# A change to a kernel

A Trainium2 kernel in raw Bass. Each change is traced through the code before it is run; then its result is given, and at the end why.

## The inputs

From the reference program:

~~~python
D_MODEL = 1024
BATCH = 1
SEQ = 512
DEPTH = 1
D_MIX = D_MODEL
N_MIXERS = 4
GROUP_W = D_MIX // N_MIXERS
HEAD_DIM = 64
N_HEADS_G = GROUP_W // HEAD_DIM
SSD_STATE = 128
SSD_CONV = 4
SSD_CHUNK = 128
RWKV_DECAY_LORA = 32
RWKV_A_LORA = 32
RWKV_GATE_LORA = 64
RWKV_GN_EPS = 64e-5
GLA_DK = GROUP_W // 2
GLA_HEAD_K = GLA_DK // N_HEADS_G
GLA_GATE_LORA = 16
GLA_GATE_TAU = 16.0
GLA_CHUNK = 64
MLSTM_CONV = 4
MLSTM_CHUNK = 64
N_EXPERTS = 32
TOP_K = 4
D_EXPERT = D_MODEL
SWIGLU_LIMIT = 7.0
SWIGLU_ALPHA = 1.702
EXPERT_BLOCK = 128
PLE_DIM = 256
DEEPNORM_ALPHA = (2 * DEPTH) ** 0.25
DEEPNORM_BETA = (8 * DEPTH) ** -0.25
LN_EPS = 1e-5
NORM_EPS = 1e-5
SSD_SPLITS = (GROUP_W, GROUP_W, SSD_STATE, SSD_STATE, N_HEADS_G)
RWKV_SPLITS = (GROUP_W, GROUP_W, GROUP_W, RWKV_DECAY_LORA, RWKV_A_LORA, RWKV_GATE_LORA)
GLA_SPLITS = (GLA_DK, GLA_DK, GROUP_W, GLA_GATE_LORA, GROUP_W)
MLSTM_SPLITS = (GROUP_W, GROUP_W, GROUP_W, N_HEADS_G, N_HEADS_G, GROUP_W)
DEPTH_2 = 2
def setup_inputs(seed=0):
    out = dict(first_inputs(seed))
    for name, value in second_inputs(seed + 1).items():
        if name != "x":
            out[name + "_2"] = value
    return out
def setup_inputs(seed=0):
    import zlib
    import numpy as np
    out = dict(_drawn_inputs(seed))
    spreads = {}
    factors = {'mlstm_i_b': 8.0,
     'da_lambda_2': 3.295,
     'da_norm_g_2': 21.443,
     'hg_lb_fwd_2': 8.0,
     'hg_lb_bwd_2': 8.0,
     'hg_norm_g_2': 29.585,
     'conv_b_2': 6.618,
     'mem_2': 3.163,
     'w_mem_kv_2': 3.192}
    for name, (base, spread) in spreads.items():
        noise = np.random.default_rng([zlib.crc32(name.encode()), seed]).standard_normal(out[name].shape)
        drawn = base * np.exp(spread * noise) if base else spread * noise
        out[name] = __import__('jax').numpy.asarray(drawn.astype(out[name].dtype))
    for name, factor in factors.items():
        out[name] = (out[name] * factor).astype(out[name].dtype)
    return out
~~~

## The kernel

This version passes the check below. Parts that the changes do not touch are left out, as marked.

~~~python
from contextlib import ExitStack, contextmanager
import numpy as np
import concourse.bass as bass
from concourse import mybir
F32 = mybir.dt.float32
I32 = mybir.dt.int32
F32R = mybir.dt.float32r
ALU = mybir.AluOpType
ACT = mybir.ActivationFunctionType
AX = mybir.AxisListType
P = 128
S = 512
NT = S // P
D = 1024
DT = D // P
H = 4
EXPERTS, TOP_K, FE = 32, 4, 1024
FF = 2816
FT = FF // P
# ... lines 20 to 23 left out
SWIGLU_LIMIT, SWIGLU_ALPHA = 7.0, 1.702
# ... lines 25 to 27 left out
GQ, GK, GV, GOG = 13, 14, 15, 17
# ... lines 29 to 38 left out
CONST_W = _at
# ... lines 40 to 45 left out
FIRST_W = _at
def constants():
    shared, first = np.zeros((P, CONST_W), np.float32), np.zeros((P, FIRST_W), np.float32)
# ... lines 49 to 135 left out
        sems = [ctx.enter_context(nc.semaphore(n)) for n in names]
# ... lines 137 to 143 left out
        sems = [ctx.enter_context(nc.semaphore(n)) for n in names]
# ... lines 145 to 159 left out
class Kit:
    def __init__(self, nc, const, cols):
        self.nc, self.const, self.cols, self.first, self.mu, self.made = nc, const, cols, None, None, 0
    def sb(self, ctx, name, shape, dtype=F32):
        self.made += 1
        return ctx.enter_context(self.nc.sbuf_tensor(f"{name}_{self.made}", shape, dtype))
    def ps(self, ctx, name, shape):
        self.made += 1
        return ctx.enter_context(self.nc.psum_tensor(f"{name}_{self.made}", shape, F32))
    def c(self, name, rows=P, part=None, width=P, base=0):
        held, (o, n) = (self.const, CONST[name]) if name in CONST else (self.first, FIRST[name])
        if part is not None:
            o, n = o + part * width, width
        return held[base:rows, o:o + n]
# ... lines 174 to 197 left out
def project(K, w, n_tiles, kt, high, low, n, out, residual=None, alpha=1.0, ring=4):
# ... lines 199 to 274 left out
def parts_of(K, x, n=S):
    with ExitStack() as ctx:
        high = K.sb(ctx, "x_high", [P, x.shape[1], n], F32R)
        low = K.sb(ctx, "x_low", [P, x.shape[1], n], F32R)
# ... lines 279 to 283 left out
    def __init__(self, K, x, gain, bias, mu, spare, sq, root, sems, high=None, low=None):
        self.K, self.x, self.gain, self.bias, self.mu, self.spare, self.sq = K, x, gain, bias, mu, spare, sq
# ... lines 286 to 295 left out
        nc, K = self.K.nc, self.K
        nc.tensor.matmul(self.spare[:, 0:P], K.c("ones"), K.c("zeros"), start=True, stop=False)
# ... lines 298 to 329 left out
        nc, K, x = self.K.nc, self.K, self.x
# ... lines 331 to 348 left out
def layer_norm(K, x, gain, bias, mean_made=False, out=None):
# ... lines 350 to 354 left out
        spare = K.ps(ctx, "spare", [P, S])
# ... lines 356 to 380 left out
        bank = K.ps(ctx, "bank", [P, 4, NT, P])
# ... lines 382 to 404 left out
def recurrences(K, U, gate_up, g, bonus, x, x_in, y):
    nc = K.nc
    L = [slice(c * P, (c + 1) * P) for c in range(NT)]
    MID = P // 2 - 1
# ... lines 409 to 478 left out
                def turn(n):
                    if n >= 2:
                        pe.wait_ge(v_taken, n - 1)
                    for j in range(NT):
                        mm = nc.tensor.transpose(B[:, 6 + n % 2, L[j]], sources[n][:, L[j]], K.c("ident"))
                    mm.then_inc(turned, 1)
# ... lines 485 to 542 left out
                    nc.tensor.matmul(B[o, h // 2, j * P:S], K.c("ones", P, 0, 64), a, start=(j == 0), stop=(j == NT - 1)).then_inc(m_summed, 1)
# ... lines 544 to 556 left out
                    mm = nc.tensor.matmul(B[0:H, n, :], K.c("ident")[:, r:r + H], U[:, NARROW, :], start=True, stop=True)
# ... lines 558 to 574 left out
                        mm = nc.tensor.transpose(B[:, 0, (q * NT + j) * H:(q * NT + j + 1) * H], rows[:, q, L[j]], K.c("ident", H, 0, H))
# ... lines 576 to 578 left out
                    mm = nc.tensor.transpose(B[:, 1, L[j]], ki[:, L[j]], K.c("ident"))
# ... lines 580 to 930 left out
def opening(K, a, x, y, U, lora, gate_up, g, bonus):
    nc = K.nc
    L = [slice(c * P, (c + 1) * P) for c in range(NT)]
    MID = P // 2 - 1
# ... lines 935 to 938 left out
    with ExitStack() as c1:
        high = K.sb(c1, "x_high", [P, DT, S], F32R)
        low = K.sb(c1, "x_low", [P, DT, S], F32R)
# ... lines 942 to 958 left out
        kk, t1, w, aa = y[:, 0:2, :], y[:, 2:4, :], y[:, 4:6, :], y[:, 6:8, :]
# ... lines 960 to 966 left out
        py, pz, pzt = ([G[:, 2 * f + i, :].rearrange("p (h t) -> p h t", t=P) for i in range(2)] for f in range(3))
# ... lines 968 to 984 left out
        with stage(nc, *names) as (block, *sems):
# ... lines 986 to 1046 left out
                def turn(n):
                    if n < 2:
                        pe.wait_ge(gates, 4)
                        pe.wait_ge(mixed, 7)
                    else:
                        pe.wait_ge(keys_ready, 3)
                        pe.wait_ge(g_taken, 1)
                        if n >= 4:
                            pe.wait_ge(taken_a if n % 2 else taken_v, n // 2 - 1)
                    for j in range(NT):
                        mm = nc.tensor.transpose(G[:, BANK[n], j * P:(j + 1) * P], items[n][0][:, j * P:(j + 1) * P], K.c("ident"))
                    mm.then_inc(turned, 1)
# ... lines 1059 to 1187 left out
                def x_part(k):
                    act.wait_ge(x_in1 if k >= 4 else x_in0, 16)
                    nc.scalar.activation(high[:, k, :], x[:, k, :], ACT.Copy).then_inc(x_high, 1)
# ... lines 1191 to 1210 left out
                def gate(f, t):
                    act.wait_ge(lora_out, f + 1)
                    dst, name = ((w, "rwkv_w0"), (aa, "rwkv_a0"))[f]
                    nc.scalar.activation(dst[:, t, :], G[:, 2 * f + t, :], ACT.Sigmoid, bias=K.col(name, t)).then_inc(gates, 1)
# ... lines 1215 to 1275 left out
            def _(dve):
                step = Own(dve, own)
                def x_part(k):
                    dve.wait_ge(x_high, k + 1)
                    nc.vector.tensor_tensor(low[:, k, :], x[:, k, :], high[:, k, :], ALU.subtract).then_inc(x_low, 1)
# ... lines 1281 to 1295 left out
                def mask(c):
                    dve.wait_ge(paired, c + 1)
                    for odd in (0, 1):
                        last = nc.vector.tensor_tensor(nt[:, c, 2 * odd:2 * odd + 2, :],
# ... lines 1300 to 1313 left out
                def conv(i, back):
                    u, name, t = CONVS[i]
                    turn = U[:, GOG + i % 2, :]
# ... lines 1317 to 1330 left out
                def mask_of(c, q):
# ... lines 1332 to 1334 left out
                    for odd in (0, 1):
                        last = nc.vector.tensor_tensor(pk[c % 2][q][:, 2 * odd:2 * odd + 2, :],
# ... lines 1337 to 1376 left out
                mid, last = runs(b)[:, :, MID:MID + 1], runs(b)[:, :, P - 1:P]
# ... lines 1378 to 1409 left out
                    step.go(nc.vector.tensor_copy(xt[:, c, :, :], spread(K.c("ident"))))
# ... lines 1411 to 1416 left out
                    step.go(nc.vector.tensor_copy(xi[:, c, :, :], spread(K.c("ident"))))
# ... lines 1418 to 1458 left out
def arrival(K, a, x, y, gates, gain, bias):
    nc = K.nc
    with ExitStack() as ctx:
# ... lines 1462 to 1476 left out
        top = K.sb(ctx, "top", [P, NT, 8])
# ... lines 1478 to 1483 left out
        bank = K.ps(ctx, "bank", [P, 2, S])
        mu = K.ps(ctx, "mu", [P, S])
        spare = K.ps(ctx, "spare", [P, S])
        ps = K.ps(ctx, "logit", [P, NT, EXPERTS])
# ... lines 1488 to 1554 left out
                nc.tensor.matmul(ps[:, :, :].rearrange("p j e -> p (j e)"), K.c("ones"), K.c("zeros"), start=True, stop=False)
# ... lines 1556 to 1560 left out
                    mm = nc.tensor.matmul(ps[:, j, :], K.c("ones", 1), rb[0:1, :], start=False, stop=(j == NT - 1))
# ... lines 1562 to 1566 left out
                        mm = nc.tensor.transpose(slots[k % 4][:, j * P:(j + 1) * P], x[:, k, j * P:(j + 1) * P], K.c("ident"))
# ... lines 1568 to 1634 left out
CHUNKS = 12
CW = 2048
SLOTS = P
AHEAD = 2
# ... lines 1639 to 1641 left out
ROWS = S + SLOTS
def dispatch(K, gates, rows, b_down, b_in, pos, gpart, over, spill, w, raw, loaded):
    nc = K.nc
    with ExitStack() as ctx:
# ... lines 1646 to 1659 left out
                            nc.tensor.matmul(place[:, j, :], K.c("ones"), routed[:, i, :], start=(i == 0), stop=False)
                        nc.tensor.matmul(place[:, j, :], K.c("strict"), routed[:, j, :], start=(j == 0), stop=True)
                    for j in range(NT):
                        mm = nc.tensor.matmul(count[:, 0:2], routed[:, j, :], K.c("ones", P, 0, 2), start=(j == 0), stop=(j == NT - 1))
                    mm.then_inc(placed, 1)
                    pe.wait_ge(over_ready, 1)
                    nc.tensor.matmul(number[:, :], few[:, 0:1], K.c("ones", EXPERTS, 0, 2), start=True, stop=True).then_inc(number_ready, 1)
# ... lines 1667 to 1682 left out
                    step.go(nc.vector.tensor_copy(gpart[:, :, :, 3], K.c("ones").rearrange("p (j e) -> p j e", j=NT)))
# ... lines 1684 to 1694 left out
        with ExitStack() as c2:
            bank = K.ps(c2, "bank", [EXPERTS, 2, S])
            with stage(nc, "turned", "row_taken", "stored") as (block, turned, row_taken, stored):
                @block.tensor
                def _(pe):
                    for q, src in enumerate((gates, late)):
                        for j in range(NT):
                            mm = nc.tensor.transpose(bank[:, q, j * P:(j + 1) * P], src[:, j, :], K.c("ident"))
                        mm.then_inc(turned, 1)
                @block.scalar
                def _(act):
                    for q in (0, 1):
                        act.wait_ge(turned, q + 1)
                        nc.scalar.activation(rows[:, q, :], bank[:, q, :], ACT.Copy).then_inc(row_taken, 1)
# ... lines 1709 to 1713 left out
def experts(K, x, gate_rows, b_down, pos, gpart, w, bias, x_rows, y_rows, raw, loaded):
    nc = K.nc
    with ExitStack() as ctx:
        wh = K.sb(ctx, "wh", [P, PARTS, CW], F32R)
        wl = K.sb(ctx, "wl", [P, PARTS, CW], F32R)
        rows = K.sb(ctx, "rows", [P, D])
# ... lines 1720 to 1750 stand in the diff
                expert(0, 0, True, False)
                with eng.Fori(0, EXPERTS // 2 - 1) as i:
                    expert(i * 2 + 1, 1, False, False)
                    expert(i * 2 + 2, 0, False, False)
                expert(EXPERTS - 1, 1, False, True)
            @block.sync
            def _(sp):
                def expert(e, odd, first, last):
                    for m in range(RAW if first else 0, CHUNKS):
                        sp.wait_ge(w_low, e * CHUNKS + (m - RAW + 1))
                        sp.dma_start(raw[:, m % RAW, :], w[bass.ds(e, 1), m, :, :].rearrange("a p n -> (a p) n")).then_inc(loaded[m % RAW], 16)
                all_experts(sp, expert)
# ... lines 1763 to 1769 stand in the diff
                    pool.indirect_dma_start(rows[:, :], None, x_rows, bass.IndirectOffsetOnAxis(idx[:, odd:odd + 1], 0),
                                            bounds_check=S - 1, oob_is_err=False).then_inc(gathered, 16)
                def expert(e, odd, first, last):
                    if not last:
# ... lines 1774 to 1784 stand in the diff
                pool.sem_inc(returned, 2)
                pool.wait_ge(trash_ready, 3)
                gather(0, 0)
                pool.wait_ge(ones_ready, 4)
                bias_of(0)
                pool.wait_ge(x_low, 2)
                all_experts(pool, expert)
            @block.tensor
            def _(pe):
                def slots(e):
                    pe.wait_ge(sel_ready, e + 1)
                    for j in range(NT):
                        mm = nc.tensor.matmul(pslot[:, 0:4], sel[:, j, :], gpart[:, j, bass.ds(e, 1), :].rearrange("p a b -> p (a b)"),
                                              start=(j == 0), stop=(j == NT - 1))
                    mm.then_inc(slots_ready, 1)
                def turn_x(e, half):
                    if half == 0:
                        pe.wait_ge(gathered, e * 16 + 16)
                    for i in range(4):
                        k = 4 * half + i
# ... lines 1805 to 1834 stand in the diff
                            k = 4 * kh + kk
                            c = slice(kk * 512, (kk + 1) * 512)
                            end = kh == 1 and kk == 3
# ... lines 1838 to 1846 stand in the diff
                            if m in (8, 9):
                                turn_x(e + 1, m - 8)
                down = [pu[:, 0, :], pu[:, 1, :], pd[:, 0, :], pd[:, 1, :]]
                slots(0)
                for i in range(DT):
                    if i >= 4:
                        pe.wait_ge(down_added, i - 3)
                    nc.tensor.matmul(down[i % 4], b_down[:, i * P:(i + 1) * P], gate_rows[:, 0, :], start=True, stop=True).then_inc(down_made, 1)
                turn_x(0, 0)
                turn_x(0, 1)
                pe.wait_ge(ones_ready, 4)
                pe.wait_ge(down_added, DT)
                all_experts(pe, expert)
            @block.scalar
            def _(act):
                def high_part(e, m, first):
                    act.wait_ge(loaded[m % RAW], e * (CHUNKS // RAW * 16) + (16 * (m // RAW) + 16))
                    if not (first and m < PARTS):
                        act.wait_ge(used, e * CHUNKS + (m - PARTS + 1))
                    nc.scalar.activation(wh[:, m % PARTS, :], raw[:, m % RAW, :], ACT.Copy).then_inc(w_high, 1)
                def weighted(e, odd, d):
# ... lines 1868 to 1882 stand in the diff
                                         ACT.Copy).then_inc(x_high, 1)
# ... lines 1884 to 1901 stand in the diff
            def _(dve):
# ... lines 1903 to 1919 stand in the diff
                                            Xh[:, 4 * half:4 * half + 4, :], ALU.subtract).then_inc(x_low, 1)
                def select(e, first):
                    if not first:
                        dve.wait_ge(slots_ready, e)
                    nc.vector.tensor_tensor(sel[:, :, :], K.c("iota").unsqueeze(1).to_broadcast([P, NT, SLOTS]),
# ... lines 1925 to 1959 stand in the diff
                for i in range(DT):
                    dve.wait_ge(down_made, i + 1)
                    nc.vector.scalar_tensor_tensor(x[:, i, :], x[:, i, :], ALPHA1, down[i % 4], ALU.mult, ALU.add).then_inc(down_added, 1)
                dve.wait_ge(ones_ready, 4)
# ... lines 1964 to 1969 stand in the diff
    with ExitStack() as ctx:
        wt = K.sb(ctx, "wt", [P, CHUNKS, CW])
        gate = K.sb(ctx, "gate", [P, S])
        brow = K.sb(ctx, "brow", [1, 2 * FE])
# ... lines 1974 to 1978 left out
        sg = K.sb(ctx, "sg", [P, 2, S])
        pg = K.ps(ctx, "pg", [P, 2, S])
        pv = K.ps(ctx, "pv", [P, 2, S])
        pd = K.ps(ctx, "pd", [P, 2, S])
        with stage(nc, "ones_ready", "x_loaded", "loaded", "up", "clipped", "sigmoid", "value", "glu", "down", "added") as (
                block, ones_ready, x_loaded, loaded, up, clipped, sigmoid, value, glu, down, added):
            @block.sync
            def _(sp):
                with sp.If(sp.value_load(over[0:1, 0:1]) > 0):
                    sp.dma_start(x[:, :, :], x_in).then_inc(x_loaded, 16)
                    with sp.Fori(0, EXPERTS) as e:
                        sp.wait_ge(added, e * DT + 2)
                        for m in range(CHUNKS):
                            sp.dma_start(wt[:, m, :], w[bass.ds(e, 1), m, :, :].rearrange("a p n -> (a p) n")).then_inc(loaded, 16)
                        sp.dma_start(gate[:, :], late[bass.ds(e, 1), :].to_broadcast([P, S])).then_inc(loaded, 16)
                        sp.dma_start(brow[:, :], bias[bass.ds(e, 1), :]).then_inc(loaded, 16)
            @block.tensor
            def _(pe):
                with pe.If(pe.value_load(over[0:1, 0:1]) > 0):
                    pe.wait_ge(ones_ready, 1)
                    pe.wait_ge(x_loaded, 16)
                    with pe.Fori(0, EXPERTS) as e:
# ... lines 2001 to 2013 stand in the diff
                        for t in range(DT):
                            pe.wait_ge(added, e * DT + (t + 1))
                            for k in range(FJ):
                                c = k % 4 * 512 + t % 4 * P
                                mm = nc.tensor.matmul(pd[:, t % 2, :], wt[:, 8 + k // 4 * 2 + t // 4, c:c + P], h[:, k, :],
                                                      start=(k == 0), stop=(k == FJ - 1))
                            mm.then_inc(down, 1)
            @block.scalar
            def _(act):
                with act.If(act.value_load(over[0:1, 0:1]) > 0):
                    with act.Fori(0, EXPERTS) as e:
                        for j in range(FJ):
                            act.wait_ge(clipped, e * FJ + (j + 1))
                            nc.scalar.activation(sg[:, j % 2, :], gt[:, j % 2, :], ACT.Sigmoid, scale=SWIGLU_ALPHA).then_inc(sigmoid, 1)
            @block.vector
            def _(dve):
                with dve.If(dve.value_load(over[0:1, 0:1]) > 0):
                    nc.vector.memset(one_row[:, :], 1.0).then_inc(ones_ready, 1)
                    dve.sem_inc(glu, 2)
                    dve.sem_inc(added, 2)
                    with dve.Fori(0, EXPERTS) as e:
# ... lines 2035 to 2051 left out
def embedding(K, a, x, gain, bias):
    nc = K.nc
    PT = PLE // P
    with ExitStack() as ctx:
# ... lines 2056 to 2065 left out
        high = K.sb(ctx, "x_high", [P, DT, S], F32R)
        low = K.sb(ctx, "x_low", [P, DT, S], F32R)
# ... lines 2068 to 2071 left out
        bank = K.ps(ctx, "bank", [P, 3, S])
        mu = K.ps(ctx, "mu", [P, S])
        spare = K.ps(ctx, "spare", [P, S])
# ... lines 2075 to 2077 left out
        with stage(nc, *names, *NORM_SEMS) as (block, *sems):
# ... lines 2079 to 2094 left out
            def _(pe):
# ... lines 2096 to 2107 left out
                def turn(k):
                    if k >= 3:
                        pe.wait_ge(added, k - 2)
                    for j in range(NT):
                        if k == 0:
                            pe.wait_ge(y_in[j], 16)
                        mm = nc.tensor.transpose(bank[:, k % 3, j * P:(j + 1) * P], yt[:, j, k * P:(k + 1) * P], K.c("ident"))
                    mm.then_inc(turned, 1)
# ... lines 2116 to 2222 left out
def first_block(K, a, x):
    nc = K.nc
    with ExitStack() as ctx:
# ... lines 2226 to 2228 left out
        with ExitStack() as c2:
            U = K.sb(c2, "U", [P, U_TILES, S])
            K.first = K.sb(c2, "first", [P, FIRST_W])
# ... lines 2232 to 2251 left out
def mixers(K, a, layer, x, cs, sn, gain, bias):
# ... lines 2253 to 2255 left out
    with ExitStack() as ctx:
        with ExitStack() as c0:
            high = K.sb(c0, "x_high", [P, DT, S], F32R)
            low = K.sb(c0, "x_low", [P, DT, S], F32R)
# ... lines 2260 to 2262 left out
        with ExitStack() as c1:
# ... lines 2264 to 2286 left out
            top = K.sb(c1, "top", [P, 2, 2])
# ... lines 2288 to 2291 left out
            L = K.ps(c1, "lev", [P, 4, 512])
            X0 = K.mu
            X1 = K.ps(c1, "misc", [P, 512])
            kk = [quad["hff"], quad["hfb"]]
# ... lines 2296 to 2353 left out
            with stage(nc, *names) as (block, *sems):
# ... lines 2355 to 2365 left out
                x_low = norm.low_ready
# ... lines 2367 to 2438 left out
                        nc.tensor.matmul(X1[:, 0:2], K.c("ones", 64), pr[:, :], start=True, stop=True).then_inc(lam_sum, 1)
# ... lines 2440 to 2444 left out
                            mm = nc.tensor.transpose(X0[:, c * P:(c + 1) * P], hout[:, t, c * P:(c + 1) * P], K.c("ident"))
# ... lines 2446 to 2480 left out
                            mm = nc.tensor.transpose(bank[:, c * P:(c + 1) * P], z[2][:, h, c * P:(c + 1) * P], K.c("ident"))
# ... lines 2482 to 2520 left out
                            mm = nc.tensor.transpose((X1, X0)[t % 2][:, c * P:(c + 1) * P], dv[:, t, c * P:(c + 1) * P], K.c("ident"))
# ... lines 2522 to 2538 left out
                    def turn(n):
                        pe.wait_ge(a_mixed, n + 1)
                        if n == 0:
                            pe.wait_ge(dv_taken, 4)
                        if n:
                            pe.wait_ge(a_stored, n)
                        for t in range(NT):
                            mm = nc.tensor.transpose(X0[:, t * P:(t + 1) * P], probs[:, n % 2, 0, t * P:(t + 1) * P], K.c("ident"))
                        mm.then_inc(a_turned, 1)
# ... lines 2548 to 2559 left out
                            mm = nc.tensor.transpose(X1[:, i * P:(i + 1) * P], kv_v[:, t, i * P:(i + 1) * P], K.c("ident"))
# ... lines 2561 to 2608 left out
                            mm = nc.tensor.transpose(X1[:, t * P:(t + 1) * P], mprobs[:, n % 2, t * P:(t + 1) * P], K.c("ident"))
# ... lines 2610 to 2957 left out
                def _(dve):
# ... lines 2959 to 3059 left out
                    def state(d, i):
                        c = order(d)[i]
                        bank = (L[:, 0, :], L[:, 1, :], X0[:, :])[i]
# ... lines 3063 to 3291 left out
def feed_forward(K, a, layer, x, gain, bias):
# ... lines 3293 to 3298 left out
    with ExitStack() as ctx:
        high = K.sb(ctx, "x_high", [P, DT, S], F32R)
        low = K.sb(ctx, "x_low", [P, DT, S], F32R)
        with ExitStack() as c0:
            sq = K.sb(c0, "sq", [P, DT, S])
        hh = K.sb(ctx, "h_high", [P, FT, S], F32R)
        hl = K.sb(ctx, "h_low", [P, FT, S], F32R)
# ... lines 3306 to 3309 left out
        sg = K.sb(ctx, "sg", [P, S])
        ps = K.ps(ctx, "ps", [P, 2, 2, S])
        acc = K.ps(ctx, "acc", [P, 2, S])
        spare = K.ps(ctx, "spare", [P, S])
        with stage(nc, "loaded0", "loaded1", "loaded2", "high_ready", "low_ready", "product", "centre", "sides", "silu", "full", "done",
# ... lines 3315 to 3338 left out
            def _(pe):
# ... lines 3340 to 3359 left out
                def up(n, g):
# ... lines 3361 to 3369 left out
                def down(t, f):
# ... lines 3371 to 3399 left out
            def _(act):
# ... lines 3401 to 3407 left out
                def middle(n, g):
                    act.wait_ge(product, 2 * n + g + 1)
                    o = n + FT * g
                    nc.scalar.activation(cv[:, g, :], ps[:, n % 2, g, :], ACT.Identity, bias=K.cols[:, bcol + o:bcol + o + 1],
                                         scale=K.cols[:, wcol + 2 * FT + o:wcol + 2 * FT + o + 1]).then_inc(centre, 1)
# ... lines 3413 to 3429 left out
            def _(dve):
# ... lines 3431 to 3452 left out
                for n in range(FT):
# ... lines 3454 to 3461 left out
                    nc.vector.tensor_tensor(sg[:, :], cv[:, 1, :], sg[:, :], ALU.mult).then_inc(full, 1)
                    dve.wait_ge(full, n + 1)
                    dve.wait_ge(done, n + 1)
                    nc.vector.tensor_tensor(hl[:, n, :], sg[:, :], hh[:, n, :], ALU.subtract).then_inc(done_low, 1)
# ... lines 3466 to 3472 left out
def second_block(K, a, x, out):
    with ExitStack() as ctx:
        cs = K.sb(ctx, "cs", [P, S])
        sn = K.sb(ctx, "sn", [P, S])
        K.mu = K.ps(ctx, "x_mu", [P, S])
        embedding(K, a, x, lambda t: K.col("ln2_g", t), lambda t: K.col("ln2_b", t))
        for layer in range(2):
            first = (lambda t: K.col("ln_in_g_2", t), lambda t: K.col("ln_in_b_2", t))
            later = (lambda t: K.col("ln2_g_2", t), lambda t: K.col("ln2_b_2", t))
            mixers(K, a, layer, x, cs, sn, *(later if layer else first))
# ... lines 3483 to 3489 stand in the diff
    w[:, 8:12] = dn.reshape(EXPERTS, 4, P, CW)
    return w
def lay_out(i):
    i = {k: np.asarray(v) for k, v in i.items()}
    rw = i["router_w"][0]
    return {
        "const": constants()[0], "first": constants()[1], "cols": pack_columns(i), "x": fm(i["x"][0]), "p": fm(i["p"][0, 0]),
        "w_in": pack_w_in(i["w_in"][0]), "w_out": tiles_of(i["w_out"][0]),
        "gla_gate_up": i["gla_gate_up"][0],
# ... lines 3499 to 3505 stand in the diff
        "w_in_2": np.stack([tiles_of(w) for w in i["w_in_2"]]),
        "w_mem_kv_2": np.stack([tiles_of(w) for w in i["w_mem_kv_2"]]),
        "w_out_2": np.stack([tiles_of(np.concatenate([w[512:1024], w[1024:1536], w[0:512]])) for w in i["w_out_2"]]),
        "w_up_2": np.ascontiguousarray(i["w_up_2"].reshape(2, DT, P, 2, FT, P).transpose(0, 4, 2, 3, 1, 5)).reshape(2, FT, P, 2 * D),
        "w_down_2": np.stack([tiles_of(w) for w in i["w_down_2"]]),
    }
def scratch(nc, a):
    a["expert_rows"] = nc.dram_tensor("expert_rows", (EXPERTS, S), F32, kind="Internal").ap()
    a["x_rows"] = nc.dram_tensor("x_rows", (ROWS, D), F32, kind="Internal").ap()
    a["y_rows"] = nc.dram_tensor("y_rows", (ROWS, D), F32, kind="Internal").ap()
    a["bias_parts"] = nc.dram_tensor("bias_parts", (EXPERTS, 2, 2 * FE), F32, kind="Internal").ap()
    a["mixture_in"] = nc.dram_tensor("mixture_in", (P, DT, S), F32, kind="Internal").ap()
def build(nc, a, out):
    scratch(nc, a)
    with ExitStack() as ctx:
        const = ctx.enter_context(nc.sbuf_tensor("const", [P, CONST_W], F32))
        cols = ctx.enter_context(nc.sbuf_tensor("cols", [P, COLS_W], F32))
        x = ctx.enter_context(nc.sbuf_tensor("x", [P, DT, S], F32))
        K = Kit(nc, const, cols)
# ... lines 3525 to 3537 left out
~~~

## The check

Each version is built for the chip and then run in the instruction-level simulator with its race detector on. The run must end, and the outputs must be finite and agree with the reference within bounds. A version can fail by a data race, a semaphore race, a deadlock, NaN or inf, wrong values, a read of memory that it has not written, or a refusal by the build. The simulator fills memory that was never written with NaN and refuses most reads of bytes that still belong to an earlier tile.

## Change 1, to the kernel above

~~~diff
--- before.py
+++ after.py
@@ -1720,31 +1720,32 @@
         Xh = K.sb(ctx, "Xh", [P, DT, SLOTS], F32R)
         Xl = K.sb(ctx, "Xl", [P, DT, SLOTS], F32R)
         sel = K.sb(ctx, "sel", [P, NT, SLOTS], F32R)
-        brow = K.sb(ctx, "brow", [P, 2 * FE], F32R)
+        brow = K.sb(ctx, "brow", [P, 512], F32R)
         ones = K.sb(ctx, "ones2", [P, P], F32R)
         trash = K.sb(ctx, "trash", [P, 2])
         spare = K.sb(ctx, "spare", [P, 1])
         idx = K.sb(ctx, "idx", [P, 2], I32)
+        back = K.sb(ctx, "back", [P, 2], I32)
         gneg = K.sb(ctx, "gneg", [P, 2])
-        rl = K.sb(ctx, "rl", [P, 256])
-        sg = K.sb(ctx, "sg", [P, 256])
-        vc = K.sb(ctx, "vc", [P, 256])
-        hb = K.sb(ctx, "hb", [P, 2, 256])
+        rl = K.sb(ctx, "rl", [P, 512])
+        sg = K.sb(ctx, "sg", [P, 512])
+        vc = K.sb(ctx, "vc", [P, 512])
+        hb = K.sb(ctx, "hb", [P, 2, 512])
         top = K.sb(ctx, "top7", [P, 2])
         hh = K.sb(ctx, "hh", [P, FE // P, SLOTS], F32R)
         hl = K.sb(ctx, "hl", [P, FE // P, SLOTS], F32R)
         y = K.sb(ctx, "y", [P, 2, D])
-        pu = K.ps(ctx, "pu", [P, 2, 512])
+        pu = K.ps(ctx, "pu", [P, 4, 512])
         pd = K.ps(ctx, "pd", [P, 2, 512])
-        px = K.ps(ctx, "px", [P, 2, 512])
-        pt = K.ps(ctx, "pt", [P, 256])
+        pt = K.ps(ctx, "pt", [P, 512])
         pslot = K.ps(ctx, "pslot", [P, 512])
+        px = pu
         with stage(nc, "bias_in", "w_high", "w_low", "used", "relu", "sigmoid",
                    "h_ready", "own", "turned", "t_high", "t_low", "sel_ready", "slots_ready", "idx_ready", "gathered",
-                   "x_turned", "x_high", "x_low", "y_ready", "scattered", "trash_ready", "ones_ready", "spared", "issued", "returned", "down_made",
-                   "down_added") as (block, *sems):
+                   "x_turned", "x_high", "x_low", "y_ready", "scattered", "trash_ready", "ones_ready", "spared", "issued", "returned", "paid",
+                   "down_made", "down_added") as (block, *sems):
             (bias_in, w_high, w_low, used, relu, sigmoid, h_ready, own, turned, t_high, t_low, sel_ready, slots_ready,
-             idx_ready, gathered, x_turned, x_high, x_low, y_ready, scattered, trash_ready, ones_ready, spared, issued, returned, down_made, down_added) = sems
+             idx_ready, gathered, x_turned, x_high, x_low, y_ready, scattered, trash_ready, ones_ready, spared, issued, returned, paid, down_made, down_added) = sems
             def halves(m):
                 return (m % 2, m // 2) if m < 8 else ((m - 8) // 2, m % 2)
             def all_experts(eng, expert):
@@ -1763,7 +1764,9 @@
             @block.gpsimd
             def _(pool):
                 def bias_of(e):
-                    pool.dma_start(brow[0:2, :].bitcast(F32), bias[bass.ds(e, 1), :, :].rearrange("a b n -> (a b) n")).then_inc(bias_in, 16)
+                    for g in range(4):
+                        pool.dma_start(brow[32 * g:32 * g + 2, :].bitcast(F32),
+                                       bias[bass.ds(e, 1), :, g * 512:(g + 1) * 512].rearrange("a b n -> (a b) n")).then_inc(bias_in, 16)
                 def gather(e, odd):
                     pool.wait_ge(idx_ready, e + 1)
                     pool.sem_inc(issued, 1)
@@ -1774,11 +1777,11 @@
                         if not first:
                             pool.wait_ge(x_low, e * 2 + 2)
                         gather(e + 1, 1 - odd)
-                        pool.wait_ge(used, e * CHUNKS + 8)
+                        pool.wait_ge(used, e * CHUNKS + 2)
                         bias_of(e + 1)
                     pool.wait_ge(y_ready, e * 2 + 2)
                     pool.sem_inc(issued, 1)
-                    pool.indirect_dma_start(y_rows, bass.IndirectOffsetOnAxis(idx[:, odd:odd + 1], 0), y[:, odd, :], None,
+                    pool.indirect_dma_start(y_rows, bass.IndirectOffsetOnAxis(back[:, odd:odd + 1], 0), y[:, odd, :], None,
                                             bounds_check=S - 1, oob_is_err=False, compute_op=ALU.add).then_inc(scattered, 16)
                     pool.wait_ge(scattered, e * 16 + 16)
                     pool.sem_inc(returned, 1)
@@ -1805,30 +1808,27 @@
                         mm = nc.tensor.transpose(px[:, half, i * P:(i + 1) * P], rows[:, k * P:(k + 1) * P], K.c("ident"))
                     mm.then_inc(x_turned, 1)
                 def turn(e, c, first):
-                    pe.wait_ge(h_ready, e * 4 + (c + 1))
+                    pe.wait_ge(h_ready, e * 2 + (c + 1))
                     if not (first and c == 0):
-                        pe.wait_ge(t_low, e * 4 + c)
-                    for i in (0, 1):
-                        mm = nc.tensor.transpose(pt[:, i * P:(i + 1) * P], hb[:, c % 2, i * P:(i + 1) * P], K.c("ident"))
+                        pe.wait_ge(t_low, e * 2 + c)
+                    for i in range(4):
+                        mm = nc.tensor.transpose(pt[:, i * P:(i + 1) * P], hb[:, c, i * P:(i + 1) * P], K.c("ident"))
                     mm.then_inc(turned, 1)
+                def biases(e):
+                    pe.wait_ge(bias_in, e * 64 + 64)
+                    pe.wait_ge(x_low, e * 2 + 2)
+                    for g in range(4):
+                        nc.tensor.matmul(pu[:, g, :], ones[32 * g:32 * g + 32, :], brow[32 * g:32 * g + 32, :], start=True, stop=False)
                 def expert(e, odd, first, last):
+                    biases(e)
                     for m in range(CHUNKS):
                         kh, g = halves(m)
                         pe.wait_ge(w_low, e * CHUNKS + (m + 1))
                         if m < 8:
-                            o, lh, ll = pu[:, g % 2, :], Xh, Xl
-                            if kh == 0:
-                                if g == 0:
-                                    pe.wait_ge(bias_in, e * 16 + 16)
-                                    pe.wait_ge(x_low, e * 2 + 1)
-                                if not (first and g < 2):
-                                    pe.wait_ge(h_ready, e * 4 + (g - 1))
-                                nc.tensor.matmul(o, ones[:, :], brow[:, g * 512:(g + 1) * 512], start=True, stop=False)
-                            elif g == 0:
-                                pe.wait_ge(x_low, e * 2 + 2)
+                            o, lh, ll = pu[:, g, :], Xh, Xl
                         else:
                             o, lh, ll = pd[:, g, :], hh, hl
-                            pe.wait_ge(t_low, e * 4 + (4 if kh else 2))
+                            pe.wait_ge(t_low, e * 2 + (kh + 1))
                             if kh == 0 and not first:
                                 pe.wait_ge(y_ready, e * 2 + (g - 1))
                         for kk in range(4):
@@ -1838,9 +1838,12 @@
                             nc.tensor.matmul(o, lh[:, k, :], wh[:, m % PARTS, c], start=(m >= 8 and kh == 0 and kk == 0), stop=False)
                             nc.tensor.matmul(o, lh[:, k, :], wl[:, m % PARTS, c], start=False, stop=False)
                             mm = nc.tensor.matmul(o, ll[:, k, :], wh[:, m % PARTS, c], start=False, stop=end)
-                        mm.then_inc(used, 1)
-                        if m in (3, 5, 7, 8):
-                            turn(e, 3 if m == 8 else (m - 3) // 2, first)
+                            if kk == 3:
+                                mm.then_inc(used, 1)
+                            if (m, kk) == (5, 1):
+                                turn(e, 0, first)
+                            if (m, kk) == (9, 0):
+                                turn(e, 1, first)
                         if not last:
                             if m == 2:
                                 slots(e + 1)
@@ -1868,15 +1871,16 @@
                     act.wait_ge(used, e * CHUNKS + (11 + d))
                     if d == 0:
                         act.wait_ge(returned, e + 1)
+                        act.wait_ge(paid, e * 2 + 2)
                     nc.scalar.activation(y[:, odd, d * 512:(d + 1) * 512], pd[:, d, :], ACT.Copy, scale=gneg[:, odd:odd + 1]).then_inc(y_ready, 1)
-                def activate(e, g):
-                    act.wait_ge(used, e * CHUNKS + (2 * g + 2))
-                    nc.scalar.activation(rl[:, :], pu[:, g % 2, 0:256], ACT.Relu, scale=-1.0, bias=top[:, 0:1]).then_inc(relu, 1)
-                    act.wait_ge(relu, e * 4 + (g + 1))
+                def gate(e, c):
+                    act.wait_ge(used, e * CHUNKS + (4 * c + 2))
+                    nc.scalar.activation(rl[:, :], pu[:, 2 * c, :], ACT.Relu, scale=-1.0, bias=top[:, 0:1]).then_inc(relu, 1)
+                    act.wait_ge(relu, e * 2 + (c + 1))
                     nc.scalar.activation(sg[:, :], rl[:, :], ACT.Sigmoid, scale=-SWIGLU_ALPHA, bias=top[:, 1:2]).then_inc(sigmoid, 1)
                 def turned_high(e, c):
-                    act.wait_ge(turned, e * 4 + (c + 1))
-                    nc.scalar.activation(hh[:, 2 * c:2 * c + 2, :], pt[:, :].rearrange("p (a b) -> p a b", a=2), ACT.Copy).then_inc(t_high, 1)
+                    act.wait_ge(turned, e * 2 + (c + 1))
+                    nc.scalar.activation(hh[:, 4 * c:4 * c + 4, :], pt[:, :].rearrange("p (a b) -> p a b", a=4), ACT.Copy).then_inc(t_high, 1)
                 def x_part(e, half):
                     act.wait_ge(x_turned, e * 2 + (half + 1))
                     nc.scalar.activation(Xh[:, 4 * half:4 * half + 4, :], px[:, half, :].rearrange("p (a b) -> p a b", a=4),
@@ -1884,18 +1888,22 @@
                 def expert(e, odd, first, last):
                     for m in range(CHUNKS):
                         high_part(e, m, first)
-                        if not first and m < AHEAD:
-                            weighted(e - 1, 1 - odd, m)
-                        if m in (5, 7, 9, 10):
-                            turned_high(e, 3 if m == 10 else (m - 5) // 2)
-                        if m in (3, 5, 7, 9):
-                            activate(e, (m - 3) // 2)
-                        if not last and m >= 10:
-                            x_part(e + 1, m - 10)
+                        if not first:
+                            if m == 0:
+                                turned_high(e - 1, 1)
+                                x_part(e, 0)
+                                x_part(e, 1)
+                            if m in (2, 3):
+                                weighted(e - 1, 1 - odd, m - 2)
+                        if m in (5, 9):
+                            gate(e, (m - 5) // 4)
+                        if m == 8:
+                            turned_high(e, 0)
                 act.wait_ge(ones_ready, 4)
                 x_part(0, 0)
                 x_part(0, 1)
                 all_experts(act, expert)
+                turned_high(EXPERTS - 1, 1)
                 for d in (0, 1):
                     weighted(EXPERTS - 1, 1, d)
             @block.vector
@@ -1903,17 +1911,18 @@
                 def low_part(e, m):
                     dve.wait_ge(w_high, e * CHUNKS + (m + 1))
                     nc.vector.tensor_tensor(wl[:, m % PARTS, :], raw[:, m % RAW, :], wh[:, m % PARTS, :], ALU.subtract).then_inc(w_low, 1)
-                def activate(e, g):
-                    dve.wait_ge(relu, e * 4 + (g + 1))
-                    nc.vector.tensor_scalar(vc[:, :], pu[:, g % 2, 256:512], SWIGLU_LIMIT, -SWIGLU_LIMIT, ALU.min, ALU.max).then_inc(own, 1)
-                    dve.wait_ge(sigmoid, e * 4 + (g + 1))
+                def gated(e, c):
+                    dve.wait_ge(sigmoid, e * 2 + (c + 1))
                     nc.vector.scalar_tensor_tensor(sg[:, :], rl[:, :], SWIGLU_LIMIT, sg[:, :], ALU.subtract, ALU.mult).then_inc(own, 1)
-                    dve.wait_ge(own, e * 8 + (2 * g + 2))
-                    nc.vector.scalar_tensor_tensor(hb[:, g % 2, :], vc[:, :], 1.0, sg[:, :], ALU.add, ALU.mult).then_inc(h_ready, 1)
+                def valued(e, c):
+                    dve.wait_ge(used, e * CHUNKS + (4 * c + 4))
+                    nc.vector.tensor_scalar(vc[:, :], pu[:, 2 * c + 1, :], SWIGLU_LIMIT, -SWIGLU_LIMIT, ALU.min, ALU.max).then_inc(own, 1)
+                    dve.wait_ge(own, e * 4 + (2 * c + 2))
+                    nc.vector.scalar_tensor_tensor(hb[:, c, :], vc[:, :], 1.0, sg[:, :], ALU.add, ALU.mult).then_inc(h_ready, 1)
                 def turned_low(e, c):
-                    dve.wait_ge(t_high, e * 4 + (c + 1))
-                    nc.vector.tensor_tensor(hl[:, 2 * c:2 * c + 2, :], pt[:, :].rearrange("p (a b) -> p a b", a=2),
-                                            hh[:, 2 * c:2 * c + 2, :], ALU.subtract).then_inc(t_low, 1)
+                    dve.wait_ge(t_high, e * 2 + (c + 1))
+                    nc.vector.tensor_tensor(hl[:, 4 * c:4 * c + 4, :], pt[:, :].rearrange("p (a b) -> p a b", a=4),
+                                            hh[:, 4 * c:4 * c + 4, :], ALU.subtract).then_inc(t_low, 1)
                 def x_part(e, half):
                     dve.wait_ge(x_high, e * 2 + (half + 1))
                     nc.vector.tensor_tensor(Xl[:, 4 * half:4 * half + 4, :], px[:, half, :].rearrange("p (a b) -> p a b", a=4),
@@ -1925,35 +1934,46 @@
                                             pos[:, :, bass.ds(e, 1)].to_broadcast([P, NT, SLOTS]), ALU.is_equal).then_inc(sel_ready, 1)
                 def index(e, odd):
                     dve.wait_ge(slots_ready, e + 1)
+                    nc.vector.tensor_scalar(spare[:, :], pslot[:, 3:4], trash[:, 1:2], trash[:, 0:1], ALU.mult, ALU.add).then_inc(spared, 1)
+                    dve.wait_ge(spared, e + 1)
+                    nc.vector.tensor_tensor(idx[:, odd:odd + 1], spare[:, :], pslot[:, 2:3], ALU.add).then_inc(idx_ready, 1)
+                def pay(e, odd):
                     dve.wait_ge(returned, e + 1)
-                    nc.vector.tensor_scalar(spare[:, :], pslot[:, 3:4], trash[:, 1:2], trash[:, 0:1], ALU.mult, ALU.add).then_inc(spared, 1)
-                    nc.vector.tensor_reduce(gneg[:, odd:odd + 1], pslot[:, 0:2], AX.X, ALU.add, negate=True).then_inc(spared, 1)
-                    dve.wait_ge(spared, e * 2 + 2)
-                    nc.vector.tensor_tensor(idx[:, odd:odd + 1], spare[:, :], pslot[:, 2:3], ALU.add).then_inc(idx_ready, 1)
+                    nc.vector.tensor_reduce(gneg[:, odd:odd + 1], pslot[:, 0:2], AX.X, ALU.add, negate=True).then_inc(paid, 1)
+                    dve.wait_ge(idx_ready, e + 1)
+                    nc.vector.tensor_copy(back[:, odd:odd + 1], idx[:, odd:odd + 1]).then_inc(paid, 1)
                 def expert(e, odd, first, last):
                     for m in range(CHUNKS):
+                        if m == 0 and not first:
+                            turned_low(e - 1, 1)
                         low_part(e, m)
+                        if m == 0 and not first:
+                            x_part(e, 0)
+                            x_part(e, 1)
                         if not last:
-                            if m == 1:
+                            if m == 2:
                                 select(e + 1, False)
-                            if m == 4:
+                            if m == 5:
                                 index(e + 1, 1 - odd)
-                        if m in (3, 5, 7, 9):
-                            activate(e, (m - 3) // 2)
-                        if m in (5, 7, 9, 10):
-                            turned_low(e, 3 if m == 10 else (m - 5) // 2)
-                        if not last and m >= 10:
-                            x_part(e + 1, m - 10)
+                            if m == 8:
+                                pay(e + 1, 1 - odd)
+                        if m in (5, 9):
+                            gated(e, (m - 5) // 4)
+                        if m in (6, 10):
+                            valued(e, (m - 6) // 4)
+                        if m == 8:
+                            turned_low(e, 0)
                 nc.vector.tensor_scalar(trash[:, 0:1], K.c("slot"), float(TRASH), None, ALU.add).then_inc(trash_ready, 1)
                 nc.vector.tensor_scalar(trash[:, 1:2], K.c("slot"), -1.0, -float(TRASH), ALU.mult, ALU.add).then_inc(trash_ready, 1)
                 nc.vector.memset(rows[:, :], 0.0).then_inc(trash_ready, 1)
                 select(0, True)
                 dve.wait_ge(trash_ready, 3)
                 index(0, 0)
+                pay(0, 0)
                 nc.vector.memset(top[:, 0:1], SWIGLU_LIMIT).then_inc(ones_ready, 1)
                 nc.vector.memset(top[:, 1:2], SWIGLU_LIMIT * SWIGLU_ALPHA).then_inc(ones_ready, 1)
                 nc.vector.tensor_copy(ones[:, :], K.c("ones")).then_inc(ones_ready, 1)
-                for part in range(0, 2 * FE, P):
+                for part in range(0, 512, P):
                     ins = nc.vector.tensor_scalar(brow[:, part:part + P], K.c("ones"), 0.0, None, ALU.mult)
                 ins.then_inc(ones_ready, 1)
                 down = [pu[:, 0, :], pu[:, 1, :], pd[:, 0, :], pd[:, 1, :]]
@@ -1964,6 +1984,7 @@
                 x_part(0, 0)
                 x_part(0, 1)
                 all_experts(dve, expert)
+                turned_low(EXPERTS - 1, 1)
 def rest_of_experts(K, over, x_in, w, bias, late, out):
     nc = K.nc
     FJ = FE // P
@@ -2001,13 +2022,13 @@
                         pe.wait_ge(loaded, e * (16 * CHUNKS + 32) + (16 * CHUNKS + 32))
                         for j in range(FJ):
                             pe.wait_ge(glu, e * FJ + (j + 1))
-                            for bank, half in ((pg, 0), (pv, 256)):
-                                o = half + j % 2 * P
-                                b = j // 2 * 512 + o
+                            for bank, of in ((pg, 0), (pv, 1)):
+                                group, o = j // 4 * 2 + of, j % 4 * P
+                                b = group * 512 + o
                                 nc.tensor.matmul(bank[:, j % 2, :], brow[0:1, b:b + P], one_row[:, :], start=True, stop=False)
                                 for k in range(DT):
                                     c = k % 4 * 512 + o
-                                    mm = nc.tensor.matmul(bank[:, j % 2, :], wt[:, j // 2 * 2 + k // 4, c:c + P], x[:, k, :],
+                                    mm = nc.tensor.matmul(bank[:, j % 2, :], wt[:, group * 2 + k // 4, c:c + P], x[:, k, :],
                                                           start=False, stop=(k == DT - 1))
                             mm.then_inc(up, 1)
                         pe.wait_ge(glu, e * FJ + (FJ + 2))
@@ -3483,7 +3504,7 @@
             feed_forward(K, a, layer, x, lambda t: K.col("ln1_g_2", 8 * layer + t), lambda t: K.col("ln1_b_2", 8 * layer + t))
         layer_norm(K, x, lambda t: K.col("ln2_g_2", 8 + t), lambda t: K.col("ln2_b_2", 8 + t), mean_made=True, out=out)
 def pack_experts(gu, down):
-    up = gu.reshape(EXPERTS, 2, 4, P, 2, 4, 256).transpose(0, 5, 1, 3, 2, 4, 6)
+    up = gu.reshape(EXPERTS, 2, 4, P, 2, 2, 512).transpose(0, 5, 4, 1, 3, 2, 6)
     dn = down.reshape(EXPERTS, 2, 4, P, 2, 512).transpose(0, 1, 4, 3, 2, 5)
     w = np.empty((EXPERTS, CHUNKS, P, CW), gu.dtype)
     w[:, 0:8] = up.reshape(EXPERTS, 8, P, CW)
@@ -3499,7 +3520,7 @@
         "rwkv_lora": np.concatenate([i["rwkv_w_up"][0], i["rwkv_a_up"][0], i["rwkv_g_up"][0]], 0),
         "router_w": np.ascontiguousarray(rw.reshape(DT, P, EXPERTS).transpose(1, 0, 2)), "router_b": i["router_b"],
         "exp_w": pack_experts(i["exp_w_gu"][0], i["exp_w_down"][0]),
-        "exp_b_gu": np.ascontiguousarray(i["exp_b_gu"][0].reshape(EXPERTS, 2, 4, 256).transpose(0, 2, 1, 3)).reshape(EXPERTS, 2 * FE),
+        "exp_b_gu": np.ascontiguousarray(i["exp_b_gu"][0].reshape(EXPERTS, 2, 2, 512).transpose(0, 2, 1, 3)).reshape(EXPERTS, 2 * FE),
         "exp_b_down": i["exp_b_down"][0],
         "ple_gate_w": tiles_of(i["ple_gate_w"][0]), "ple_proj": tiles_of(i["ple_proj"][0]),
         "mem_2": fm(i["mem_2"][0]), "positions_2": i["positions_2"],
~~~

### Trace

1. Hunks in the diff's order.
   - Buffers: `brow` goes from 2048 to 512 columns; `back` is new; `rl`, `sg`, `vc` and `hb` widen; `pu` grows to 4 banks; `pt` becomes 512 wide; `px` becomes another name for `pu`; semaphore `paid` is new.
   - GpSimd: `bias_of` issues four DMAs, at partitions 0, 32, 64 and 96. The wait before the next bias falls to `used` +2. The scatter indexes through `back`.
   - TensorE: two `turn`s per expert instead of four; `biases(e)` fills four banks; `used` is incremented inside the `kk` loop.
   - ScalarE: `gate` replaces `activate`; the waits of `weighted` and `turned_high` and the places of those calls and `x_part` change.
   - VectorE: `gated`, `valued` and `pay` replace `activate` and part of `index`; the preamble clears only 512 columns of `brow`; a final `turned_low` is added.
   - `rest_of_experts`, `pack_experts` and `exp_b_gu`: gate and value now come in 512-wide groups.

2. Space. PSUM is `pu` 4 + `pd` 2 + `pt` 1 + `pslot` 1 = 8 banks, 16 KiB. The Trainium skill's PSUM page gives 8 banks per partition, so these tensors fill it exactly. Their earlier bytes were 4096+4096+4096+1024+2048 = 15 KiB. In SBUF, `brow` gives back 6144 bytes, the wider tiles take 3072+2048, and `back` takes 8. The net is smaller.

3. Is the smaller `brow` complete and safe? Each expert raises `bias_in` by 4·16 = 64, and `biases` waits for `e * 64 + 64`: 64 at e=0, 1024 at e=15, 2048 at e=31. Rows 32g and 32g+1 hold the parts. The other 30 rows of each group are zero, from the four 128-column `tensor_scalar` writes, and Pool waits `ones_ready` 4 before its first DMA. The next DMAs wait for `used` 12e+2, after all four bias matmuls. The operands start at rows 0, 32, 64 and 96, which are legal row tile positions, and each row tile writes its own bank. This closes.

4. Accumulation. `halves` gives m=0,1 to bank 0, m=2,3 to bank 1, m=4,5 to bank 2 and m=6,7 to bank 3. The start flag comes from `biases`, and the stop comes at kh=1, kk=3. No transpose enters a bank whose group is open: at m=8 `turn_x(e+1, 0)` writes bank 0, closed at m=1, and at m=9 bank 1, closed at m=3.

5. Does `px = pu` destroy unread values in the steady state? Bank 0 is read by `gate(e,0)` and bank 1 by `valued(e,0)`. `turn(e,0)` at (5,1) waits `h_ready` 2e+1, and the increment comes from the last `valued` operation, which waited `own` 4e+2 and `sigmoid`. Both reads are finished before m=8. Then `biases(e+1)` waits `x_low` 2(e+1)+2, so both x halves have been read. Banks 2 and 3 are covered by `h_ready` 2e+2 at (9,0). For e=0, 15 and 30 the same counts hold.

6. Is the alias also safe in the preamble? TensorE runs:
   `down = [pu[:, 0, :], pu[:, 1, :], pd[:, 0, :], pd[:, 1, :]]`
   with `if i >= 4: pe.wait_ge(down_added, i - 3)`.
   - i=4 waits for 1 and writes `pu` bank 0.
   - i=5 waits for 2 and writes `pu` bank 1.
   - i=6 waits for 3 and writes `pd` bank 0.
   - i=7 waits for 4 and writes `pd` bank 1.
   
   After the loop TensorE knows only `down_added` ≥ 4, which covers the reads of i=0..3. The second use of `pu` bank 0 (i=4) is finished only at 5, and that of bank 1 (i=5) only at 6.

7. The next calls are `turn_x(0, 0)` and `turn_x(0, 1)`, which transpose into `px[:, 0, :]` and `px[:, 1, :]`, now `pu` banks 0 and 1. Only afterwards come `pe.wait_ge(ones_ready, 4)` and `pe.wait_ge(down_added, DT)`. In `turn_x` the only wait is `pe.wait_ge(gathered, e * 16 + 16)`, 16 for e=0.
   Could `gathered` carry the order? Pool's `gather(0, 0)` waits `trash_ready` 3 and `idx_ready` 1. VectorE raises `idx_ready` in `index(0, 0)`, before its loop of `scalar_tensor_tensor(x[:, i, :], ..., down[i % 4], ...)`. So `gathered` ≥ 16 says nothing about the reads at i=4 and i=5.
   Could `down_made` carry it? It runs from TensorE to VectorE only. The order is open.

8. The race by hand: VectorE has done i=3 and `down_added` is 4. TensorE issues i=7, and if the gather has landed it goes on to transpose `rows` into `pu` bank 0. VectorE may still be reading that bank for i=4. The transpose overwrites the product, and the simultaneous write and read of one bank is the collision that the PSUM page warns about. The old `px` had its own banks, so the late wait was harmless there.

9. Index lifetime. `index(e+1)` at m=5 rewrites the `idx` slot of expert e-1, while the scatter of e-1 uses `back`. `pay(e+1)` waits `returned` e+2; two increments are given at the start, so scatters 0..e-1 are done. `weighted` waits `paid` 2e+2, hence `gneg` and `back` are written before `y_ready` lets Pool scatter. This closes.

10. Progress. At (5,1) TensorE waits for `valued(e,0)`, which VectorE runs after low part 6. ScalarE's high part 6 needs `used` 12e+7-PARTS, and 12e+5 is available. At m=10 TensorE waits `t_low` 2e+2, made by `turned_high(e, 1)` behind `high_part(e+1, 0)`, which needs `used` 12e+13-PARTS with 12e+10 available. PARTS must be at least 3, and its line is left out; this stays undecided.

11. Layout. `reshape(EXPERTS, 2, 4, P, 2, 2, 512).transpose(0, 5, 4, 1, 3, 2, 6)` orders chunks by column group, gate/value, then row half: chunk = 2·group + kh, group = 2c + of. The fallback's `group = j // 4 * 2 + of` matches, and for j=7 gives groups 2 and 3 at offset 384. The bias transpose has the same order.

12. Weighing. The preamble race in steps 6 to 8 rests on printed lines, is met before the first expert, and lacks an ordering edge on every schedule. The PARTS question comes later and is open. The forecast is a data race on `pu` banks 0 and 1 between TensorE's `turn_x(0, ...)` and VectorE's adds for i=4 and i=5.

Verdict before the run: it fails with a data race (chance of passing: 5 in 100).

### Result

The version failed with a data race.

~~~text
PsumBankConflict: PSUM bank conflict (core 0): DVE READ(pu_114) and the earlier PE WRITE(pu_114) both use PSUM bank 0, partitions 0-31, and nothing orders them: the earlier instruction is PE instruction #1808 and engine DVE is only synchronized with PE instructions through #1801.
Prior Instruction I-4658 :  PE Matmult out=[dt.float32@pu_114_set+384:[[2048, 128], [1, 128]]] in=[dt.float32@const_set:[[3331, 128], [1, 128]], dt.float32@rows_95_set+384:[[1024, 128], [1, 128]]] start_tensor_calc=True stop_tensor_calc=True is_transpose=True tile_size=(128, 128) tile_position=(0, 0)  update:S[x_turned]++1
Current Instruction I-5934 : DVE TensorScalarPtr wait:S[down_made]>=5 out=[dt.float32@x_set+2048:[[4096, 128], [1, 512]]] in=[dt.float32@x_set+2048:[[4096, 128], [1, 512]], 1.189207115002721, dt.float32@pu_114_set:[[2048, 128], [1, 512]]] op0=AluOpType.mult reverse0=False op1=AluOpType.add reverse1=False apply_transpose=False is_tensor_scalar_addr=False is_scalar_tensor_tensor=True is_tensor_tensor_scan=False negate_second_output=False  update:S[down_added]++1
~~~

## Trying a fix

Steps 6 to 8 found it. The DVE read is `down_made` >= 5, at `x_set+2048`: i=4. PE #1801 made its bank; #1802 to #1804 are i=5 to 7, and #1805 to #1808 are `turn_x(0, 0)`. The repair tried here orders both `pu` reads before the transposes.

~~~diff
--- before.py
+++ after.py
@@ -1856,8 +1856,8 @@
                         pe.wait_ge(down_added, i - 3)
                     nc.tensor.matmul(down[i % 4], b_down[:, i * P:(i + 1) * P], gate_rows[:, 0, :], start=True, stop=True).then_inc(down_made, 1)
+                pe.wait_ge(down_added, DT)
                 turn_x(0, 0)
                 turn_x(0, 1)
                 pe.wait_ge(ones_ready, 4)
-                pe.wait_ge(down_added, DT)
                 all_experts(pe, expert)
             @block.scalar
~~~

`down_added` reaches DT only after all eight adds, so both reads of `pu` banks 0 and 1 precede the transposes. The adds need only `down_made`, already issued, so the earlier wait adds no cycle. No space or count changes. What remains is step 10: `turned_high(e, 1)` behind `high_part(e+1, 0)` deadlocks if PARTS is 2; at 3 or 4 it progresses. The steady-state banks and buffers trace closed, so passing is likely. Chance of passing: 83 in 100.

The patched version passed the check.

The run confirms that the moved wait cures the fault and that the patched version completes; it was not run on a chip. The wait orders slightly more than needed: 6 would cover both `pu` reads, so overlap with the last two adds is given up. The forecast's "The adds need only `down_made`" is false: on VectorE they also follow `index(0, 0)` and `pay(0, 0)`, which wait for `slots_ready` and `returned`. The moved wait still adds no cycle, since TensorE runs `slots(0)` before the bias loop and Pool raises `returned` before its first gather.

## Why change 1 failed

A rotating bank is free only after its last reader. The last wait inside the bias loop covers only the first use of each bank, and the gather's own chain starts before the adds. Before the change `px` had two banks of its own, so the later `pe.wait_ge(down_added, DT)` was early enough.

By the rule on the Trainium skill's PSUM page, a TensorE write at the same time as a VectorE read of one bank and quadrant raises a collision, and the read mostly returns wrong data. An early transpose also destroys the product. A chip would be harmed whenever the timing meets (not run).

The trace in hindsight. The forecast was right. Step 6 decided it, with step 7 excluding the other two orders, and step 8 names the very pair of accesses.

Three side remarks are false. Step 3 says "Pool waits `ones_ready` 4 before its first DMA"; `gather(0, 0)` is issued earlier, and the wait precedes the first bias DMA, which is what the argument needs. Step 5 says that the last `valued` operation "waited `own` 4e+2 and `sigmoid`"; the `sigmoid` wait stands in `gated`, and `valued` waits for `used` 12e+4 and `own` 4e+2. The conclusion holds. Step 10 says that `t_low` 2e+2 is "made by `turned_high(e, 1)`"; that call raises `t_high`, and `turned_low(e, 1)` on VectorE waits for it and raises `t_low`. The bound on PARTS is the same.

Step 10 rested on the left-out value of PARTS. The patched version keeps those waits and ends, so that doubt is settled for the simulator.

To carry over. When a PSUM tensor becomes another name for an existing one, list every use of both in the preamble as well as the loop, and check that the waits before the new write cover the final use of each rotating bank, not just the use one round earlier.
